# A change to a kernel

A Trainium2 kernel in raw Bass. Each change is traced through the code before it is run; then its result is given, and at the end why.

## The inputs

From the reference program:

~~~python
D_MODEL = 1024
BATCH = 1
SEQ = 1024
DEPTH = 1
DEC_BATCH = 8
DEC_SEQ = 1
PAST_LEN = 8192
PAGE_SIZE = 128
GDN_HEAD_DIM = 128
GDN_WIDTH = D_MODEL // 2
GDN_HEADS = GDN_WIDTH // GDN_HEAD_DIM
GDN_CHUNK = 64
CONV_WIDTH = 4
S5_CH_PER_GROUP = 16
S5_WIDTH = D_MODEL - GDN_WIDTH
S5_GROUPS = S5_WIDTH // S5_CH_PER_GROUP
S5_STATE = 64
MIX_WIDTH = GDN_WIDTH + S5_WIDTH
QKV_WIDTH = 3 * GDN_WIDTH
IN_COLS = QKV_WIDTH + GDN_WIDTH + 2 * GDN_HEADS + S5_WIDTH
N_EXPERTS = 16
N_EXPERT_GROUPS = 4
EXPERTS_PER_GROUP = N_EXPERTS // N_EXPERT_GROUPS
TOP_K = 2
D_EXPERT = 256
NORM_EPS = 1e-6
kernel_name = 'hymba_gdn_s5_grouped_moe_step'
~~~

The reference program's inputs, by name, type and shape:

~~~text
x_prompt: float32 [1, 1024, 1024]
x_sample: float32 [8, 1, 1024]
c_prompt: float32 [1, 1024]
c_sample: float32 [8, 1024]
state_conv: float32 [1, 8, 3, 1536]
state_gdn: float32 [1, 8, 4, 128, 128]
state_s5_re: float32 [1, 8, 32, 64]
state_s5_im: float32 [1, 8, 32, 64]
norm1_g: float32 [1, 1024]
norm2_g: float32 [1, 1024]
w_ada: float32 [1, 1024, 6144]
b_ada: float32 [1, 6144]
w_in: float32 [1, 1024, 2568]
conv_w: float32 [1, 4, 1536]
a_log: float32 [1, 4]
dt_bias: float32 [1, 4]
gdn_norm_g: float32 [1, 128]
s5_lambda_re: float32 [1, 32, 64]
s5_lambda_im: float32 [1, 32, 64]
s5_log_dt: float32 [1, 32]
s5_b_re: float32 [1, 32, 64, 16]
s5_b_im: float32 [1, 32, 64, 16]
s5_c_re: float32 [1, 32, 16, 64]
s5_c_im: float32 [1, 32, 16, 64]
s5_d: float32 [1, 512]
s5_glu_w: float32 [1, 512, 512]
s5_glu_b: float32 [1, 512]
s5_norm_g: float32 [1, 512]
w_out: float32 [1, 1024, 1024]
w_router: float32 [1024, 16]
b_router: float32 [16]
w_gate: float32 [1, 16, 1024, 256]
w_up: float32 [1, 16, 1024, 256]
w_down: float32 [1, 16, 256, 1024]
final_g: float32 [1024]
~~~

## The kernel

This version passes the check below. Parts that the changes do not touch are left out, as marked.

~~~python
from contextlib import ExitStack
import concourse.bass as bass
from concourse import mybir
ALU = mybir.AluOpType
ACT = mybir.ActivationFunctionType
AX = mybir.AxisListType
F32 = mybir.dt.float32
I32 = mybir.dt.int32
U32 = mybir.dt.uint32
P = 128
D = 1024
KD = D // P
SEQ = 1024
NT = SEQ // P
DEC = 8
T = SEQ + DEC
HEADS = 4
GW = 512
# ... lines 19 to 22 left out
CH = 16
# ... lines 24 to 28 left out
EXPERTS = 16
# ... lines 30 to 35 left out
        self.sem, self.at, self.n = sem, at, 0
    def did(self, ins, name=None):
        ins.then_inc(self.sem, 1)
        self.n += 1
        if name is not None:
            self.at[name] = self.n
    def wait(self, eng, name):
        eng.wait_ge(self.sem, self.at.get(name, 1))
    def drain(self, eng):
        if self.n:
            eng.wait_ge(self.sem, self.n)
def emit(nc, A, O, marks):
# ... lines 48 to 54 left out
    with ctx:
        sb = lambda name, shape, dt=F32: ctx.enter_context(nc.sbuf_tensor(name, shape, dt))
        ps = [ctx.enter_context(nc.psum_tensor(f"bank{i}", [P, 512], F32)) for i in range(8)]
        ident = sb("ident", [P, P])
# ... lines 59 to 63 left out
        small = sb("small", [P, 64])
        cT = sb("cT", [P, KD, 9])
        B_ADA, N1G, N2G, CONVW, GNG, SNG = 0, 48, 56, 64, 112, 113
        def bc(ap, shape, axis=2):
            return ap.unsqueeze(axis).to_broadcast(shape)
# ... lines 69 to 85 left out
        V = msb("V", [P, GROUPS, LAGS, CH])
        Vd_room = msb("Vd", [P, GW])
        Vd = Vd_room[0:DEC, :]
        NG = 8
# ... lines 90 to 188 left out
        MOST = -(-((2 * T + EXPERTS * (SLICE - 1)) // SLICE + LANES - 1) // LANES)
# ... lines 190 to 192 left out
        with nc.Block() as block:
            @block.sync
            def _(sp):
# ... lines 196 to 215 left out
                def s5_constants():
                    sp.dma_start(hp[:, 0, :], A["dt_bias"][0:1, :].to_broadcast([P, HEADS])).then_inc(hp_land, 16)
                    sp.dma_start(hp[:, 1, :], A["a_log"][0:1, :].to_broadcast([P, HEADS])).then_inc(hp_land, 16)
# ... lines 219 to 221 left out
                    sp.dma_start(dtl[:, :], s5["log_dt"].unsqueeze(0).to_broadcast([P, GROUPS])).then_inc(s5_land, 16)
# ... lines 223 to 231 left out
                def zero_rows(lo, hi):
                    for n in range(lo, hi):
                        sp.dma_start(ys_d[n * 2 * P:(n + 1) * 2 * P, :].rearrange("(p a) (h c) -> p (a h) c", p=P, h=2),
                                     Z[:, NT, :].unsqueeze(1).to_broadcast([P, 4, 512])).then_inc(zland, 16)
# ... lines 236 to 268 left out
            def _(t):
# ... lines 270 to 324 left out
                lo, hi = range(4), range(4, KD)
# ... lines 326 to 665 left out
            def _(v):
# ... lines 667 to 673 left out
                def inverse_rms(lo, hi, name):
                    act.wait(v, f"ss{hi - 1}")
# ... lines 676 to 725 left out
                def tt(out, x, y, op, name=None, wait=True):
                    if wait:
                        dve.drain(v)
                    dve.did(v.tensor_tensor(out, x, y, op), name)
# ... lines 730 to 917 left out
        t3 = lambda name, shape: s3.enter_context(nc.sbuf_tensor(name, shape, F32))
        dec = t3("dec", [P, 256])
# ... lines 920 to 927 left out
        h2_d = dram("h2_d", (T, D))
# ... lines 929 to 932 left out
        S = XS[:, 512:1024].rearrange("p (h n) -> p h n", h=HEADS)
# ... lines 934 to 959 left out
        with nc.Block() as block:
# ... lines 961 to 979 left out
            def _(g):
# ... lines 981 to 1022 left out
                for c in range(2, NT):
                    diagonal(c)
                    h = c - 2
                    if h < HEADS:
# ... lines 1027 to 1029 left out
                        for half_ in range(2):
                            if half_:
                                pe.wait(g, f"outer{h}_0")
# ... lines 1033 to 1038 left out
            def _(t):
# ... lines 1040 to 1086 left out
                def decode_outer(h, half_):
                    pool.wait(t, f"Um{h}_{half_}")
                    if h or half_:
                        dve.wait(t, f"Sd{h}_0" if half_ else f"Sd{h - 1}_1")
# ... lines 1091 to 1378 left out
        t4 = lambda name, shape: s4.enter_context(nc.sbuf_tensor(name, shape, F32))
        yy = t4("yy", [P, 4 * T + 9 * GW])
# ... lines 1381 to 1383 left out
        t4 = lambda name, shape: s4a.enter_context(nc.sbuf_tensor(name, shape, F32))
# ... lines 1385 to 1418 left out
        with nc.Block() as block:
# ... lines 1420 to 1465 left out
            def _(t):
# ... lines 1467 to 1485 left out
                def turn_ada(q):
                    act.wait(t, f"ada_row{q}")
                    act.wait(t, f"x1_{min(q + 1, 3)}")
# ... lines 1489 to 1494 left out
                for q in range(4):
# ... lines 1496 to 1517 left out
                    if q > 0:
                        act.wait(t, f"x1_{q - 1}")
                    if q > 1:
                        dve.wait(t, f"mod{q - 2}")
                    lo, hi = q * NG, (q + 1) * NG
# ... lines 1523 to 1567 left out
            def _(a):
                for q in range(4):
# ... lines 1570 to 1576 left out
                    if q > 0:
                        pe.wait(a, f"x1_{q - 1}")
# ... lines 1579 to 1584 left out
                    pe.wait(a, f"x1_{q}")
# ... lines 1586 to 1593 left out
                    for bnk in range(2):
                        c0 = (q * NG + 4 * bnk) * CH
# ... lines 1596 to 1605 left out
                def tt(out, x, y, op, name=None, wait=True):
                    if wait:
                        dve.drain(v)
                    dve.did(v.tensor_tensor(out, x, y, op), name)
# ... lines 1610 to 1678 left out
        X2 = sb("X2", [P, 9, D])
# ... lines 1680 to 1687 left out
        t6 = lambda name, shape, dt=F32: s6.enter_context(nc.sbuf_tensor(name, shape, dt))
        H2 = t6("H2", [P, 9, D])
# ... lines 1690 to 1695 left out
        def glu_sync(sp):
            sp.dma_start(glu_w, A["s5_glu_w"][0].rearrange("(k p) n -> p k n", p=P)).then_inc(g_land, 16)
            sp.dma_start(glu_b, A["s5_glu_b"][0:1, :].to_broadcast([P, GW])).then_inc(g_land, 16)
            sp.dma_start(w_out[:, :, :], A["w_out"][0].rearrange("(k p) n -> p k n", p=P)).then_inc(land6, 16)
            sp.dma_start(X2[:, 0:NT, :], A["x_prompt"][0].rearrange("(i p) d -> p i d", p=P)).then_inc(land6, 16)
            sp.dma_start(X2[0:DEC, NT, :], A["x_sample"].rearrange("b o d -> (b o) d")).then_inc(land6, 16)
            for n in range(2):
                sp.dma_start(w_r[:, :, n, :], A["w_router"].rearrange("(k p) e -> p k e", p=P)).then_inc(rland, 16)
            sp.dma_start(b_r[:, :], A["b_router"].unsqueeze(0).to_broadcast([P, EXPERTS])).then_inc(rland, 16)
# ... lines 1705 to 1766 left out
        def glu_vector(v):
            def scaled(r):
                lo, hi = (0, 6, 9)[r:r + 2]
# ... lines 1770 to 1775 left out
            def evict(i):
# ... lines 1777 to 1779 left out
                gdve.did(v.tensor_tensor(dst, ps[4 + i % 2][:, :].rearrange("p (k n) -> p k n", k=4)[:, :, 0:n],
                                         bc(vecT[:, SNG:SNG + 4], [P, 4, n]), ALU.mult), f"oT{i}")
            def mean(r):
                lo, hi = (0, 6, 9)[r:r + 2]
                gact.wait(v, f"ss{hi - 1}")
                gdve.did(v.tensor_scalar(small[:, 10 + lo:10 + hi], small[:, lo:hi], 1.0 / GW, EPS, ALU.mult, ALU.add), f"ms{r}")
            dve.did(v.tensor_scalar(A2[:, :, :], modT[:, SC2:SC2 + 8, :], 1.0, None, ALU.add))
            dve.drain(v)
            dve.did(v.tensor_tensor(A2[:, :, :], A2[:, :, :], bc(vecT[:, N2G:N2G + 8], [P, 8, 9]), ALU.mult), "A2")
# ... lines 1789 to 1815 left out
        rowsP = V[:, :, :, :].rearrange("p g k c -> p (g k c)")[:, 0:3 * D].rearrange("p (n d) -> p n d", n=3)
        rowsD = Yt[0:DEC, :, :].rearrange("p i n -> p (i n)")[:, 0:3 * D].rearrange("p (n d) -> p n d", n=3)
        r6 = room(small_room[:, :])
        A2 = r6(P, KD, 9)
        w_r, lg_part = r6(P, KD, 2, EXPERTS), r6(P, P)
        pos_n = Yt[:, 8, 2 * KD * EXPERTS:2 * KD * EXPERTS + P]
        w_rg = Yt[:, 8, 0:2 * KD * EXPERTS].rearrange("p (k n e) -> p k n e", k=KD, n=2)
        shift_lg = r6(P, EXPERTS)
        pick16, pick_dec = r6(P, EXPERTS), r6(P, DEC)
        h2T = V[:, :, :, :].rearrange("p g k c -> p (g k c)")[:, 3 * D:4 * D].rearrange("p (k n) -> p k n", k=KD)
        EE = [P, 9, EXPERTS]
        BUFS = 3
        wgu = hw[:, :, 0:(BUFS + 1) * 2 * FE].rearrange("p k (b n) -> p b k n", b=BUFS + 1)
        wdn = yy[:, 0:(BUFS + 1) * 2 * D].rearrange("p (b k n) -> p b k n", b=BUFS + 1, k=2)
# ... lines 1830 to 1841 left out
        ids, spot = r6(P, 9).bitcast(I32), r6(P, 9, 2).bitcast(U32)
        h2_out = sem("h2_out")
        lg, sel, oh1, oh2 = (r6(*EE) for _ in range(4))
        cnt, before = r6(*EE), r6(P, 10, EXPERTS)
        mk, tmp = r6(*EE), r6(*EE)
        ebase = r6(P, EXPERTS)
        pair = r6(P, 36, 3)
        pmax = r6(P, 36, 2)
        gsum, gtop = r6(P, 9, 4), r6(P, 9, 4)
        col = r6(P, 8, 9)
        rank_e = r6(P, 16)
        S2_ = MOST + 1
        sidx = r6(P, S2_, EXPERTS)
        cmp_ = r6(P, S2_, EXPERTS)
        ex = r6(P, 5, EXPERTS)
        el, blk = r6(P, S2_), r6(P, S2_)
        listed_at = r6(P, S2_).bitcast(I32)
        row_in = r6(P, 1)
        e_row, q_row = r6(1, LANES, S2_), r6(1, LANES, S2_)
        n_row, n_off = r6(1, BUFS, S2_), r6(1, BUFS)
        valid = r6(P, 1)
# ... lines 1863 to 1869 stand in the diff
        pe, act, dve, pool = steps("s6_pe"), steps("s6_act"), steps("s6_dve"), steps("s6_pool")
        GT1, SH2, SC2, GT2 = 16, 24, 32, 40
        moe_room = room(H2[:, :, :].rearrange("p i d -> p (i d)"))
        xin = [moe_room(P, D) for p in range(2)]
        xT = [moe_room(P, KD, P) for p in range(2)]
        sg = [moe_room(P, FE) for p in range(2)]
        hh_ = [moe_room(P, FE) for p in range(2)]
# ... lines 1877 to 1884 stand in the diff
        y_half, xT_half, silu_set = sem("y_half"), sem("xT_half"), sem("silu_set")
        xT_ps, xT_sb, gu_ps, silu_sb, h_sb, aT_ps, aT_sb, dn_ps, y_sb = (sem(n) for n in (
            "xT_ps", "xT_sb", "gu_ps", "silu_sb", "h_sb", "aT_ps", "aT_sb", "dn_ps", "y_sb"))
        ids_v, ys_v = (x.rearrange("(s p) d -> s p d", p=P) for x in (ids_d, ys_d))
        def tiles(eng, body, tail):
# ... lines 1890 to 1899 left out
        yn, gt2P, fg = vrows[:, 0:2 * D].rearrange("p (b d) -> p b d", b=2), vrows[:, 2 * D:3 * D], vrows[:, 3 * D:4 * D]
        gt2D = Yt[0:DEC, :, :].rearrange("p i n -> p (i n)")[:, 3 * D:4 * D]
        wide = hw[:, :, :].rearrange("p k t -> p (k t)")
        sq8 = wide[:, 0:2 * D].rearrange("p (b d) -> p b d", b=2)
        sqj = wide[:, 2 * D:3 * D]
        diag = wide[:, 3 * D:3 * D + 512].rearrange("p (b j n) -> p b j n", b=2, j=2)
        YA = 6
        ya = [wide[:, 2 * (n + 2) * D:2 * (n + 3) * D].rearrange("p (j d) -> p j d", j=2) for n in range(YA)]
        fland, ygot, y_fin = sem("fland"), [sem(f"ygot{n}") for n in range(YA)], [sem(f"y_fin{n}") for n in range(2)]
        fpe, fact, fdve = steps("s8_pe"), steps("s8_act"), steps("s8_dve")
        def moe_sync(sp):
            dve.wait(sp, "slots")
            for e in range(BUFS, EXPERTS):
                done = sp.value_load(exp_t[0:1, e - BUFS:e - BUFS + 1], min_val=1, max_val=MOST)
# ... lines 1914 to 1933 stand in the diff
                for b in range(BUFS):
# ... lines 1935 to 1941 stand in the diff
                if s > 0:
                    weights(s, dn_in, 5, 16, dn_ready)
            def tail(s):
# ... lines 1945 to 1955 stand in the diff
            return 0 if s == 0 else eng.value_load(slot_t[0:1, s, 1:2], min_val=0, max_val=BUFS - 1)
        def gate_up_copy(eng, copy, n, s):
            b = second(eng, s)
            if s == 0:
                eng.wait_ge(gu_in[0], 33)
            else:
                eng.wait_ge(gu_ready, s)
                eng.wait_ge(gu_ps, s)
            copy(wgu[:, BUFS, 4 * n:4 * n + 4, :], wgu[:, bass.ds(b, 1), 4 * n:4 * n + 4, :].rearrange("p o k n -> p (o k) n")).then_inc(gu_two[n], 1)
        def down_copy(eng, copy, n, s):
# ... lines 1966 to 1968 left out
            else:
                eng.wait_ge(dn_ready, s)
                eng.wait_ge(dn_ps, s)
            copy(wdn[:, BUFS, n, :], wdn[:, bass.ds(b, 1), n, :].rearrange("p o n -> p (o n)")).then_inc(dn_two[n], 1)
        def moe_tensor(t):
            def buffers(s):
                first = 0 if s == 0 else t.value_load(slot_t[0:1, s, 0:1], min_val=0, max_val=BUFS - 1)
                return first, BUFS
            def transposes(s):
                p = s % 2
                t.wait_ge(x_in[p], 16 * (s // 2 + 1))
                if s > 0:
                    t.wait_ge(xT_sb, s)
                for k in range(KD):
                    mm = t.transpose(ps[k // 4][:, (k % 4) * P:(k % 4 + 1) * P], xin[p][:, k * P:(k + 1) * P], ident[:, :])
# ... lines 1984 to 1989 left out
            def gate_up(s, bufs):
# ... lines 1991 to 1998 left out
                for k in range(KD):
                    if k % 4 == 0:
                        t.wait_ge(gu_two[k // 4], s + 1)
                    for j in range(LANES):
                        lane = slice(j * SLICE, (j + 1) * SLICE)
                        mm = t.matmul(ps[2 + p][lane, :], xT[p][:, k, lane], wgu[:, bass.ds(bufs[j], 1), k, :].rearrange("p o n -> p (o n)"),
                                      start=(k == 0), stop=(k == KD - 1))
                mm.then_inc(gu_ps, 1)
            def down(s, bufs):
# ... lines 2008 to 2016 left out
                for half_ in range(2):
                    for k in range(2):
                        for j in range(LANES):
                            lane = slice(j * SLICE, (j + 1) * SLICE)
                            mm = t.matmul(ps[5 + half_][lane, :], aT[s % 2][:, k, lane],
                                          wdn[:, bass.ds(bufs[j], 1), k, half_ * 512:(half_ + 1) * 512].rearrange("p o n -> p (o n)"),
                                          start=(k == 0), stop=(k == 1))
                mm.then_inc(dn_ps, 1)
# ... lines 2025 to 2031 left out
                elif s == 0:
                    dve.wait(t, "slots")
# ... lines 2034 to 2044 stand in the diff
            def out(s):
                p = s % 2
                a.wait_ge(dn_ps, s + 1)
# ... lines 2048 to 2050 left out
                a.activation(yo[p][:, 512:D], ps[6][:, :], ACT.Copy).then_inc(y_sb, 1)
# ... lines 2052 to 2054 left out
            def body(s):
# ... lines 2056 to 2059 left out
                gate_up_copy(a, copy, 0, s + 1)
                a.activation(sg[p][:, :], ps[2 + p][:, 0:FE], ACT.Silu).then_inc(silu_sb, 1)
                down_copy(a, copy, 0, s)
                if s > 0:
                    out(s - 1)
            def tail(s):
                out(s)
                for p in range(2):
# ... lines 2068 to 2075 stand in the diff
            dve.wait(a, "slots")
            tiles(a, body, tail)
        def moe_vector(v, positions):
# ... lines 2079 to 2086 left out
            def a_copy(s):
                v.wait_ge(aT_ps, s + 1)
                if s >= 2:
                    v.wait_ge(dn_ps, s - 1)
                v.tensor_copy(aT[s % 2][:, :, :].rearrange("p k n -> p (k n)"), ps[4][:, 0:FE]).then_inc(aT_sb, 1)
# ... lines 2092 to 2098 stand in the diff
                    dve.wait(v, "slots")
                else:
                    a_copy(s - 1)
                gate_up_copy(v, v.tensor_copy, 1, s + 1)
# ... lines 2103 to 2108 left out
            tiles(v, body, a_copy)
        def tt(v, out, x, y, op, name=None):
            dve.drain(v)
            dve.did(v.tensor_tensor(out, x, y, op), name)
# ... lines 2113 to 2115 left out
        def slices(v):
# ... lines 2117 to 2125 left out
            tt(v, cmp_[:, :, :], bc(upto, SS, 1), sidx[:, :, :], ALU.is_le)
            dve.drain(v)
            dve.did(v.tensor_reduce(el[:, :], cmp_[:, :, :], AX.X, ALU.add), "el")
            tt(v, cmp_[:, :, :], cmp_[:, :, :], bc(left, SS, 1), ALU.mult)
            dve.drain(v)
            dve.did(v.tensor_reduce(blk[:, :], cmp_[:, :, :], AX.X, ALU.add))
            tt(v, blk[:, :], blk[:, :], sidx[:, :, 0], ALU.add)
            ts(v, blk[:, :], blk[:, :], float(BLOCKS * LANES - 1), float(SLICE), ALU.min, ALU.mult)
# ... lines 2134 to 2139 stand in the diff
            ts(v, q_row, e_row, 1.0 / BUFS, 0.5 / BUFS - 0.5, ALU.mult, ALU.add)
            ts(v, q_row, q_row, ROUND, -ROUND, ALU.add, ALU.add)
            dve.drain(v)
# ... lines 2143 to 2147 left out
            tt(v, n_row, bc(q_row[:, 0, :], [1, BUFS, S2_], 1), bc(n_off, [1, BUFS, S2_]), ALU.add)
# ... lines 2149 to 2165 left out
        def fin_gpsimd(g):
            dve.wait(g, "pos")
            g.wait_ge(y_done, 1)
            for i in range(9):
# ... lines 2170 to 2172 left out
                for j in range(2):
                    g.indirect_dma_start(ya[i % YA][0:n, j, :], None, ys_d, bass.IndirectOffsetOnAxis(ap=pos[0:n, i, j:j + 1], axis=0)).then_inc(ygot[i % YA], 16)
        def fin_tensor(t):
            for half_ in range(2):
                for k in range(4):
                    t.matmul(ps[2 + half_][:, k * P:(k + 1) * P], modT[:, GT2 + 4 * half_ + k, 0:1].to_broadcast([P, P]), ident[:, :], start=True, stop=True)
# ... lines 2179 to 2193 left out
        def fin_scalar(a):
# ... lines 2195 to 2207 left out
            for i in range(10):
                if i < 9:
# ... lines 2210 to 2212 left out
                    fact.did(a.activation(sqj[0:n, :], X2[0:n, i, :], ACT.Square, accum_out=small[0:n, i:i + 1]), f"ss{i}")
                    if i + 2 < 9:
                        diagonals(i + 2)
                if 1 <= i < 10:
                    n = P if i - 1 < NT else DEC
                    fdve.wait(a, f"ms{i - 1}")
                    fact.did(a.activation(small[0:n, 9 + i:10 + i], small[0:n, 9 + i:10 + i], ACT.Sqrt), f"rms{i - 1}")
        def fin_vector(v):
            fact.wait(v, "gt2")
            v.wait_ge(fland, 16)
            for i in range(11):
                if i < 9:
# ... lines 2225 to 2232 left out
                    fdve.did(v.tensor_tensor(X2[0:n, i, :], X2[0:n, i, :], mix, ALU.add), f"x{i}")
                if 1 <= i < 10:
                    m = P if i - 1 < NT else DEC
                    fact.wait(v, f"ss{i - 1}")
                    fdve.did(v.tensor_scalar(small[0:m, 9 + i:10 + i], small[0:m, i - 1:i], 1.0 / D, EPS, ALU.mult, ALU.add), f"ms{i - 1}")
                if 2 <= i < 11:
                    m = P if i - 2 < NT else DEC
                    fact.wait(v, f"rms{i - 2}")
                    fdve.did(v.reciprocal(small[0:m, 18 + i:19 + i], small[0:m, 8 + i:9 + i]))
# ... lines 2242 to 2245 left out
                    fdve.did(v.scalar_tensor_tensor(out=yn[0:m, j % 2, :], in0=X2[0:m, j, :], scalar=small[0:m, 20 + j:21 + j], in1=fg[0:m, :],
                                                   op0=ALU.mult, op1=ALU.mult), f"yn{j}")
        with nc.Block() as block:
            @block.sync
            def _(sp):
# ... lines 2251 to 2254 left out
                for i in ORDER:
                    n = P if i < NT else DEC
                    if i == ORDER[5]:
                        pe.wait(sp, f"mix{ORDER[4]}_1")
                        load_gate_up(sp, 0)
                    elif i == ORDER[8]:
# ... lines 2261 to 2264 left out
                    sp.dma_start(h2_d[i * P:i * P + n, :], H2[0:n, i, :]).then_inc(h2_out, 16)
                    if i == NT:
                        load_down(sp, 2)
                pe.wait(sp, f"lg{ORDER[8]}")
                sp.dma_start(fg, A["final_g"].unsqueeze(0).to_broadcast([P, D])).then_inc(fland, 16)
# ... lines 2270 to 2272 left out
            def _(g):
# ... lines 2274 to 2284 left out
                pool.did(g.memset(lg[:, :, :], 0.5))
                pool.did(g.memset(valid[:, :], 0.0))
                pool.did(g.memset(before[:, 0, :], 0.0))
# ... lines 2288 to 2300 left out
                pool.did(g.iota(ids, pattern=[[P, 9]], base=0, channel_multiplier=1))
                pool.did(g.iota(ebase[:, :], pattern=[[REGION * P, EXPERTS]], base=0, channel_multiplier=0,
                                allow_small_or_imprecise_dtypes=True))
                pool.drain(g)
                pool.did(g.affine_select(out=upx[:, :], in_=upx[:, :], compare_op=ALU.is_gt, fill=0.0, base=0,
                                         pattern=[[1, P]], channel_multiplier=-1), "consts")
# ... lines 2307 to 2324 stand in the diff
                rows = X2 if i < NT else H2
                dve.wait(t, f"x1_{i}" if i < NT else f"H2_{i}")
                if i != ORDER[0]:
                    act.wait(t, f"h2T{ORDER[ORDER.index(i) - 1]}")
                for k in range(KD):
                    mm = t.transpose(ps[4 + k // 4][:, (k % 4) * P:(k % 4) * P + n], rows[0:n, i, k * P:(k + 1) * P], ident[0:n, 0:n])
# ... lines 2331 to 2337 stand in the diff
                        dve.wait(t, f"lgr{prev}")
                    else:
                        act.wait(t, f"lg{prev}")
                else:
                    act.wait(t, "rowD4")
                    dve.wait(t, "w_rg")
                wr = w_rg if i < NT else w_r
                for k in range(KD):
                    j = 32 * (k % 4)
                    mm = t.matmul(ps[6][j:j + 32, 0:n], wr[:, k, :, :].rearrange("p n e -> p (n e)"), h2T[:, k, 0:n], start=(k < 4), stop=(k >= 4))
                pe.did(mm, f"lgp{i}")
            def shift(t):
                act.wait(t, "rowD5")
                for k in range(KD):
                    mm = t.matmul(ps[7][:, 0:EXPERTS], modT[:, SH2 + k, 0:1].to_broadcast([P, P]), w_r[:, k, 0, :], start=(k == 0), stop=(k == KD - 1))
# ... lines 2353 to 2359 stand in the diff
                dve.wait(t, f"cnt{r}")
                if r > 0:
                    dve.wait(t, f"pos{r - 1}")
                t.matmul(ps[7][:, 0:(hi - lo) * EXPERTS], upx[:, :], cnt[:, lo:hi, :].rearrange("p i e -> p (i e)"), start=True, stop=False)
                pe.did(t.matmul(ps[7][:, 0:(hi - lo) * EXPERTS], ones_m[:, :], before[:, at:at + hi - lo, :].rearrange("p i e -> p (i e)"), start=False, stop=True), f"ranks{r}")
            @block.tensor
            def _(t):
# ... lines 2367 to 2382 left out
                for a, i in enumerate(ORDER):
                    for half_ in range(2):
                        b, cols = 2 * (a % 2) + half_, slice(half_ * 512, (half_ + 1) * 512)
                        if a >= 2:
                            dve.wait(t, f"mix{ORDER[a - 2]}_{half_}")
                        for k in range(KD):
# ... lines 2389 to 2393 left out
                            if a in BESIDE and (half_, k) == (0, 3):
                                route_T(t, BESIDE[a])
                                if a >= 6:
                                    ranks(t, a - 6)
                            if a in BESIDE and (half_, k) == ((1, 1) if a > 1 else (1, 6)):
                                logits(t, BESIDE[a])
                            if a == 1 and half_ == 1 and k in (3, 4):
                                (shift(t) if k == 3 else route(t, BESIDE[a]))
                            if a == 4 and (half_, k) == (1, 5):
                                route_T(t, NT)
                            if a == 5 and half_ == 0 and k in (0, 2):
                                (route if k == 0 else logits)(t, NT)
# ... lines 2406 to 2408 left out
                        if half_ == 0 and a >= 2 and a in BESIDE:
                            route(t, BESIDE[a])
                    if i == NT:
# ... lines 2412 to 2427 stand in the diff
            @block.scalar
            def _(a):
# ... lines 2430 to 2433 left out
                def route_copy(i):
                    n = P if i < NT else DEC
                    pe.wait(a, f"h2T{i}")
                    for half_ in range(2):
                        act.did(a.activation(h2T[:, 4 * half_:4 * half_ + 4, 0:n],
                                             ps[4 + half_][:, :].rearrange("p (k n) -> p k n", k=4)[:, :, 0:n], ACT.Copy), f"h2T{i}")
                def scores(i):
# ... lines 2441 to 2446 stand in the diff
                    else:
                        pe.wait(a, f"lg{i}")
                        act.did(a.activation(lg[0:n, i, :], ps[6][0:n, 256:256 + EXPERTS], ACT.Sigmoid), f"lg{i}")
                pool.wait(a, "consts")
                for at, i in enumerate(ORDER):
# ... lines 2452 to 2455 left out
                    if i == NT:
                        for half_ in range(2):
                            pe.wait(a, f"part{half_}")
# ... lines 2459 to 2470 stand in the diff
                            decode_row(4)
                            decode_row(5)
                        scores(BESIDE[at + 1])
                    if i == NT:
                        route_copy(i)
                        scores(i)
# ... lines 2477 to 2479 left out
            def _(v):
# ... lines 2481 to 2485 left out
                dve.did(v.tensor_tensor(w_rg[:, :, :, :].rearrange("p k n e -> p k (n e)"), w_r[:, :, :, :].rearrange("p k n e -> p k (n e)"),
                                        bc(A2[:, :, 0], [P, KD, 2 * EXPERTS]), ALU.mult), "w_rg")
                dve.did(v.memset(ex[:, 3, :], 1.0))
                def raw_logits(i):
                    pe.wait(v, f"lg{i}")
                    dve.did(v.scalar_tensor_tensor(out=lg[:, i, :], in0=ps[6][:, 256:256 + EXPERTS], scalar=small[:, 20 + i:21 + i], in1=shift_lg[:, :],
                                                   op0=ALU.mult, op1=ALU.add), f"lgr{i}")
                def choose(r):
                    lo, hi = ROUTED[r][0], ROUTED[r][-1] + 1
                    n, g = hi - lo, 4 * (hi - lo)
                    act.wait(v, f"lg{hi - 1}")
                    shape, one, two = [P, n, EXPERTS], oh1[:, lo:hi, :], oh2[:, lo:hi, :]
                    sl, m_ = sel[:, lo:hi, :], mk[:, lo:hi, :]
                    pr, pm = pair[:, 0:g, :], pmax[:, 0:g, :]
                    gs_, gt_ = gsum[:, 0:n, :], gtop[:, 0:n, :]
                    dve.did(v.tensor_tensor(sl, lg[:, lo:hi, :], bc(b_r[:, :], shape, 1), ALU.add))
                    x4 = sl.rearrange("p i (g a b) -> p (i g) a b", a=2, b=2)
                    dve.drain(v)
                    dve.did(v.tensor_tensor(pm, x4[:, :, :, 0], x4[:, :, :, 1], ALU.max))
                    dve.did(v.tensor_tensor(pr[:, :, 0:2], x4[:, :, :, 0], x4[:, :, :, 1], ALU.add))
                    tt(v, pr[:, :, 2], pm[:, :, 0], pm[:, :, 1], ALU.add)
                    dve.drain(v)
                    dve.did(v.tensor_reduce(gs_.rearrange("p i g -> p (i g)"), pr, AX.X, ALU.max))
                    dve.drain(v)
                    c0, c1 = col[:, 0, 0:n], col[:, 1, 0:n]
                    dve.did(v.tensor_reduce(c0, gs_, AX.X, ALU.max))
                    tt(v, gt_, gs_, bc(c0, [P, n, 4]), ALU.is_equal)
                    tt(v, gt_, gt_, bc(rank_e[:, 12:16], [P, n, 4], 1), ALU.mult)
                    dve.drain(v)
                    dve.did(v.tensor_reduce(c0, gt_, AX.X, ALU.max))
                    tt(v, gt_, gt_, bc(c0, [P, n, 4]), ALU.is_equal)
                    dve.drain(v)
                    dve.did(v.tensor_scalar(gt_, gt_, 1e30, -1e30, ALU.mult, ALU.add))
                    tt(v, sl.rearrange("p i (g r) -> p (i g) r", r=4), sl.rearrange("p i (g r) -> p (i g) r", r=4),
                       gt_.rearrange("p i g -> p (i g)").unsqueeze(2).to_broadcast([P, g, 4]), ALU.add)
                    for oh in (one, two):
                        dve.drain(v)
                        dve.did(v.tensor_reduce(c1, sl, AX.X, ALU.max))
                        tt(v, m_, sl, bc(c1, shape), ALU.is_equal)
                        tt(v, m_, m_, bc(rank_e[:, :], shape, 1), ALU.mult)
                        dve.drain(v)
                        dve.did(v.tensor_reduce(c1, m_, AX.X, ALU.max))
                        tt(v, oh, m_, bc(c1, shape), ALU.is_equal)
                        if oh is one:
                            dve.drain(v)
                            dve.did(v.scalar_tensor_tensor(out=sl, in0=oh, scalar=-2e30, in1=sl, op0=ALU.mult, op1=ALU.add))
                    tt(v, cnt[:, lo:hi, :], one, two, ALU.add)
                    if hi == 9:
                        dve.drain(v)
                        dve.did(v.tensor_scalar(cnt[:, NT, :], cnt[:, NT, :], valid[:, :], None, ALU.mult))
                    for x in range(n):
                        tt(v, before[:, PLACE[r] + x + 1, :], before[:, PLACE[r] + x, :], cnt[:, lo + x, :], ALU.add, f"cnt{r}")
                def place(r):
                    lo, hi = ROUTED[r][0], ROUTED[r][-1] + 1
                    n = hi - lo
                    shape, m_, t_ = [P, n, EXPERTS], mk[:, lo:hi, :], tmp[:, lo:hi, :]
                    pe.wait(v, f"ranks{r}")
                    dve.did(v.tensor_tensor(t_, ps[7][:, 0:n * EXPERTS].rearrange("p (i e) -> p i e", e=EXPERTS), bc(ebase[:, :], shape, 1), ALU.add))
                    for j, oh in enumerate((oh1, oh2)):
                        tt(v, m_, oh[:, lo:hi, :], t_, ALU.mult)
                        dve.drain(v)
# ... lines 2547 to 2552 stand in the diff
                    for half_ in range(2):
                        b, c0 = 2 * (at % 2) + half_, half_ * 512
                        if at == 1 and half_ == 1:
# ... lines 2556 to 2558 left out
                        if at in BESIDE and half_ == 1:
                            raw_logits(BESIDE[at])
                        if half_ == 0 and at in (5, 6, 7):
# ... lines 2562 to 2596 stand in the diff
                    dve.did(v.tensor_tensor(ex[:, 2, :], ex[:, 1, :], ex[:, 0, :], ALU.subtract))
                    dve.drain(v)
                    dve.did(v.scalar_tensor_tensor(out=ex[:, 2, :], in0=ex[:, 2, :], scalar=float(SLICE), in1=ebase[:, :], op0=ALU.mult, op1=ALU.subtract))
                    tt(v, sel[:, :, :], tmp[:, :, :], bc(ex[:, 2, :], EE, 1), ALU.add)
                    for n, oh in enumerate((oh1, oh2)):
                        tt(v, mk[:, :, :], oh[:, :, :], sel[:, :, :], ALU.mult)
                        dve.drain(v)
                        dve.did(v.tensor_reduce(col[:, 5 + n, :], mk[:, :, :], AX.X, ALU.add))
                    dve.drain(v)
                    dve.did(v.tensor_copy(pos[:, :, :], col[:, 5:7, :].rearrange("p n i -> p i n")), "pos")
                    for n, oh in enumerate((oh1, oh2)):
                        tt(v, tmp[:, :, :], oh[:, :, :], lg[:, :, :], ALU.mult)
                        dve.drain(v)
                        dve.did(v.tensor_reduce(col[:, 2 + n, :], tmp[:, :, :], AX.X, ALU.add))
                    tt(v, col[:, 4, :], col[:, 2, :], col[:, 3, :], ALU.add)
                    dve.drain(v)
                    dve.did(v.reciprocal(col[:, 4, :], col[:, 4, :]))
                    for n in range(2):
                        tt(v, combine[:, :, n], col[:, 2 + n, :], col[:, 4, :], ALU.mult, "combine")
# ... lines 2616 to 2622 left out
_OUTS = [("y_p", (1, SEQ, D)), ("y_s", (DEC, 1, D)), ("conv_p", (1, 1, CW - 1, QKV)), ("gdn_p", (1, 1, HEADS, P, P)),
# ... lines 2624 to 2627 left out
    for _ in range(2):
# ... lines 2629 to 2642 left out
~~~

## The check

Each version is built for the chip and then run in the instruction-level simulator with its race detector on. The run must end, and the outputs must be finite and agree with the reference within bounds. A version can fail by a data race, a semaphore race, a deadlock, NaN or inf, wrong values, a read of memory that it has not written, or a refusal by the build. The simulator fills memory that was never written with NaN and refuses most reads of bytes that still belong to an earlier tile. The race detector takes semaphore waits and drains, with what follows from them, as order. Queue order serves between TensorE's matmuls and transposes, except in the row-tile case below; on another engine it does not order a compute instruction's write after an earlier compute instruction's read, whatever the distance. It also counts as data races, when nothing orders them, two engines on one PSUM bank and 32-partition quadrant, reads included; two matmuls from different row tiles of one tiling mode into one bank and quadrant; and two Pool instructions in which different Q7 cores both read or both write the same 16 partitions, the cores being counted from each operand's start partition. A wait on an engine's compute instruction covers its earlier compute instructions. Most reads of SBUF or PSUM bytes last written under another tensor's name are refused, padding included.

## Change 1, to the kernel above

~~~diff
--- before.py
+++ after.py
@@ -1863,7 +1863,8 @@
         upx = r6(P, P)
         ones_m = r6(P, P)
         ORDER = (0, 1, 2, NT, 3, 4, 5, 6, 7)
-        ROUTED, PLACE = ((0, 1, 2), (NT,), (3, 4), (5, 6), (7,)), (0, 3, 4, 6, 8)
+        ROUTED, PLACE = ((0, 1, 2), (NT,), (3, 4), (5, 6, 7)), (0, 3, 4, 6)
+        END = ORDER[8]
         BESIDE = {at: ORDER[at - 1 if at != 4 else 2] for at in range(1, 9) if at != 3}
         dec_part = H2[:, 7, :]
         scat = sem("scat")
@@ -1877,8 +1878,8 @@
         aT = [moe_room(P, 2, P) for p in range(2)]
         yo = [moe_room(P, D) for p in range(2)]
         who = [r6(P, 1).bitcast(I32) for p in range(2)]
-        ids_f, who_f = r6(P, 1), r6(P, 1)
-        hit = cmp_[:, :, :].rearrange("p s e -> p (s e)")[:, 0:2 * P].rearrange("p (j n) -> p j n", j=2)
+        ids_f = r6(P, 9)
+        hit = yy[:, 6 * D:6 * D + 18 * P].rearrange("p (i n) -> p i n", n=P)
         y_done = sem("y_done")
         who_in = [sem(f"who_in{p}") for p in range(2)]
         x_in, y_out = ([sem(f"{n}{p}") for p in range(2)] for n in ("x_in", "y_out"))
@@ -1914,20 +1915,22 @@
                 sp.wait_ge(gu_ps, done)
                 load_gate_up(sp, e)
                 if e > BUFS:
-                    sp.wait_ge(dn_ps, before)
+                    sp.wait_ge(dn_ps, free)
                     load_down(sp, e - 1)
-                before = done
-            sp.wait_ge(dn_ps, before)
+                free = done
+            sp.wait_ge(dn_ps, free)
             load_down(sp, EXPERTS - 1)
-        def moe_gpsimd(g):
+        def moe_gpsimd(g, scatter):
             def list_in(s):
                 if s >= 2:
                     g.wait_ge(x_in[s % 2], 16 * (s // 2))
                 g.indirect_dma_start(who[s % 2][:, :], None, ids_d, bass.IndirectOffsetOnAxis(ap=listed_at[:, s:s + 1], axis=0)).then_inc(who_in[s % 2], 16)
             def rows_in(s):
-                g.wait_ge(who_in[s % 2], 16 * (s // 2 + 1))
                 if s >= 2:
+                    g.wait_ge(who_in[s % 2], 16 * (s // 2))
                     g.wait_ge(xT_ps, s - 1)
+                else:
+                    dve.wait(g, f"who{s}")
                 g.indirect_dma_start(xin[s % 2][:, :], None, h2_d, bass.IndirectOffsetOnAxis(ap=who[s % 2][:, 0:1], axis=0)).then_inc(x_in[s % 2], 16)
             def weights(s, landed, first, unit, ready):
                 need = [g.value_load(slot_t[0:1, s, first + b:first + b + 1], min_val=1, max_val=unit * -(-EXPERTS // BUFS) + 1) for b in range(BUFS)]
@@ -1935,7 +1938,8 @@
                     g.wait_ge(landed[b], need[b])
                 g.sem_inc(ready, 1)
             def body(s):
-                rows_in(s + 1)
+                if s > 0:
+                    rows_in(s + 1)
                 if s + 2 <= MOST:
                     list_in(s + 2)
                 weights(s + 1, gu_in, 2, 32, gu_ready)
@@ -1945,11 +1949,11 @@
                 weights(s, dn_in, 5, 16, dn_ready)
                 g.wait_ge(x_in[(s + 1) % 2], 16 * ((s + 1) // 2 + 1))
             g.wait_ge(h2_out, 16 * 9)
-            dve.wait(g, "who")
-            g.indirect_dma_start(xin[0][:, :], None, h2_d, bass.IndirectOffsetOnAxis(ap=who[0][:, 0:1], axis=0)).then_inc(x_in[0], 16)
+            rows_in(0)
+            scatter(3)
+            rows_in(1)
             g.wait_ge(scat, 16 * 18)
             dve.wait(g, "listed")
-            list_in(1)
             dve.wait(g, "slots")
             tiles(g, body, tail)
         def second(eng, s):
@@ -2034,11 +2038,17 @@
             def tail(s):
                 act_transposes(s)
                 down(s, buffers(s))
+            dve.wait(t, "listed")
+            pe.did(t.matmul(ps[6][:, 0:P], blk[:, 1:2].to_broadcast([P, P]), ident[:, :], start=True, stop=True), "row1")
             for j in range(LANES):
-                if j == 0:
-                    dve.wait(t, "el")
                 mm = t.matmul(ps[5][0:1, P + j * S2_:P + (j + 1) * S2_], ident[:, j * SLICE:j * SLICE + 1], el[:, :], start=True, stop=True)
             pe.did(mm, "e_rows")
+            dve.wait(t, "hit1")
+            for j in range(2):
+                for i in range(9):
+                    n = P if i < NT else DEC
+                    mm = t.matmul(ps[4][:, 0:1], hit[0:n, 9 * j + i, :], ids_f[0:n, i:i + 1], start=(j == 0 and i == 0), stop=(j == 1 and i == 8))
+            pe.did(mm, "who1")
             transposes(0)
             tiles(t, body, tail)
         def moe_scalar(a):
@@ -2068,8 +2078,8 @@
                     a.wait_ge(y_out[p], 16 * ((s + 2 - p) // 2))
                 a.activation(sg[0][:, 0:1], sg[0][:, 0:1], ACT.Copy).then_inc(y_done, 1)
             copy = lambda out, in_: a.activation(out, in_, ACT.Copy)
-            dve.wait(a, "el")
-            gate_up_copy(a, copy, 0, 0)
+            for n in range(2):
+                gate_up_copy(a, copy, n, 0)
             a.wait_ge(h2_out, 16 * 9)
             a.activation(sg[1][:, 0:1], ident[:, 0:1], ACT.Silu).then_inc(silu_set, 1)
             a.wait_ge(silu_set, 1)
@@ -2092,7 +2102,11 @@
             def body(s):
                 p = s % 2
                 if s == 0:
-                    gate_up_copy(v, v.tensor_copy, 1, 0)
+                    pe.wait(v, "row1")
+                    for j in range(2):
+                        dve.did(v.tensor_tensor(hit[:, 9 * j:9 * j + 9, :], bc(ps[6][:, 0:P], [P, 9, P], 1), bc(col[:, 5 + j, :], [P, 9, P]), ALU.is_equal), "hit1")
+                    pe.wait(v, "who1")
+                    dve.did(v.tensor_copy(who[1][:, :], ps[4][:, 0:1]), "who1")
                     x_copy(0)
                     expert_rows(v)
                     positions()
@@ -2134,6 +2148,7 @@
             ts(v, blk[:, :], blk[:, :], row_in[:, 0:1], None, ALU.add, None)
             dve.drain(v)
             dve.did(v.tensor_copy(listed_at[:, :], blk[:, :]), "listed")
+            dve.drain(v)
         def expert_rows(v):
             pe.wait(v, "e_rows")
             dve.did(v.tensor_scalar(e_row[:, :, :].rearrange("p j s -> p (j s)"), ps[5][0:1, P:P + LANES * S2_], float(EXPERTS - 1), None, ALU.min))
@@ -2307,18 +2322,16 @@
                 g.wait_ge(ids_clear, 16)
                 dve.wait(g, "w_rg")
                 pool.did(g.iota(pos_n[:, :], pattern=[[1, P]], base=0, channel_multiplier=0, allow_small_or_imprecise_dtypes=True))
-                pool.did(g.tensor_copy(ids_f[:, :], ids[:, ORDER[8]:ORDER[8] + 1]), "numbers")
-                for r, tiles in enumerate(ROUTED):
-                    if r == 4:
-                        g.wait_ge(scat, 16 * 16)
-                        g.dma_start(who[0][:, :], ids_v[0]).then_inc(who_in[0], 16)
-                        g.wait_ge(who_in[0], 16)
+                pool.did(g.tensor_copy(ids_f[:, :], ids[:, :]), "numbers")
+                def scatter(r):
                     dve.wait(g, f"pos{r}")
-                    for i in tiles:
+                    for i in ROUTED[r]:
                         n = P if i < NT else DEC
                         for j in range(2):
                             g.indirect_dma_start(ids_d, bass.IndirectOffsetOnAxis(ap=spot[0:n, i, j:j + 1], axis=0), ids[0:n, i:i + 1], None).then_inc(scat, 16)
-                moe_gpsimd(g)
+                for r in range(3):
+                    scatter(r)
+                moe_gpsimd(g, scatter)
                 fin_gpsimd(g)
             def route_T(t, i):
                 n = P if i < NT else DEC
@@ -2331,7 +2344,8 @@
                 pe.did(mm, f"h2T{i}")
             def route(t, i):
                 n = P if i < NT else DEC
-                act.wait(t, f"h2T{i}")
+                if i != END:
+                    act.wait(t, f"h2T{i}")
                 if i != ORDER[0]:
                     prev = ORDER[ORDER.index(i) - 1]
                     if prev < NT:
@@ -2353,7 +2367,8 @@
                 pe.did(mm, "shift")
             def logits(t, i):
                 n = P if i < NT else DEC
-                act.wait(t, f"lgp{i}")
+                if i != END:
+                    act.wait(t, f"lgp{i}")
                 pe.did(t.matmul(ps[6][0:n, 256:256 + EXPERTS], lg_part[:, 0:n], pick16[:, :], start=True, stop=True), f"lg{i}")
             def ranks(t, r):
                 lo, hi, at = ROUTED[r][0], ROUTED[r][-1] + 1, PLACE[r]
@@ -2412,16 +2427,29 @@
                         for half_ in range(2):
                             act.wait(t, f"part{half_}")
                             pe.did(t.matmul(ps[2 * (a % 2) + half_][0:DEC, :], pick_dec[:, :], dec_part[:, half_ * 512:(half_ + 1) * 512], start=True, stop=True), f"mix{i}_{half_}")
+                for half_ in range(2):
+                    dve.wait(t, f"x1_{END}" if half_ else f"x1_{END}_0")
+                    if half_ == 0:
+                        act.wait(t, f"h2T{ORDER[7]}")
+                    for k in range(4):
+                        mm = t.transpose(ps[4 + half_][:, k * P:(k + 1) * P], X2[:, END, (4 * half_ + k) * P:(4 * half_ + k + 1) * P], ident[:, :])
+                    pe.did(mm, f"h2T{END}_{half_}")
+                dve.wait(t, f"h2T{END}")
+                route(t, END)
+                dve.wait(t, f"lgp{END}")
+                logits(t, END)
+                pool.wait(t, "numbers")
+                dve.wait(t, "hit_2")
+                def numbers(t, i, first, last):
+                    n = P if i < NT else DEC
+                    return t.matmul(ps[4][:, 0:1], hit[0:n, i, :], ids_f[0:n, i:i + 1], start=first, stop=last)
+                for i in (0, 1, 2, NT, 3, 4):
+                    numbers(t, i, i == 0, False)
                 ranks(t, 3)
-                route_T(t, ORDER[8])
-                route(t, ORDER[8])
-                logits(t, ORDER[8])
-                ranks(t, 4)
                 pe.did(t.matmul(ps[5][:, 0:EXPERTS], ones_m[:, :], before[:, 9, :], start=True, stop=True), "total")
-                dve.wait(t, "hit")
-                pool.wait(t, "numbers")
-                for j in range(2):
-                    mm = t.matmul(ps[4][:, 0:1], hit[:, j, :], ids_f[:, :], start=(j == 0), stop=(j == 1))
+                dve.wait(t, "hit_3")
+                for i in ROUTED[3]:
+                    mm = numbers(t, i, False, i == ROUTED[3][-1])
                 pe.did(mm, "who")
                 moe_tensor(t)
                 fin_tensor(t)
@@ -2441,6 +2469,8 @@
                     n = P if i < NT else DEC
                     pe.wait(a, f"lgp{i}")
                     act.did(a.activation(lg_part[:, 0:n], ps[6][:, 0:n], ACT.Copy), f"lgp{i}")
+                    if i == ORDER[7]:
+                        return
                     if i < NT:
                         dve.wait(a, f"lgr{i}")
                         act.did(a.activation(lg[:, i, :], lg[:, i, :], ACT.Sigmoid), f"lg{i}")
@@ -2459,12 +2489,12 @@
                             act.did(a.activation(dec_part[:, half_ * 512:(half_ + 1) * 512], ps[2 * (at % 2) + half_][:, :], ACT.Copy), f"part{half_}")
                     dve.wait(a, f"x1_{i}")
                     act.did(a.activation(H2[0:n, i, :], X2[0:n, i, :], ACT.Square, accum_out=small[0:n, i:i + 1]), f"ss{i}")
-                    if at == 8:
-                        route_copy(i)
                     dve.wait(a, f"ms{i}")
                     act.did(a.activation(small[0:n, 10 + i:11 + i], small[0:n, 10 + i:11 + i], ACT.Sqrt), f"rms{i}")
                     if at == 8:
-                        scores(i)
+                        act.did(a.activation(dec[:, 0:1], ident[:, 0:1], ACT.Sigmoid))
+                        dve.wait(a, f"lgr{i}")
+                        act.did(a.activation(lg[:, ORDER[7]:END + 1, :], lg[:, ORDER[7]:END + 1, :], ACT.Sigmoid), f"lg{i}")
                     elif at + 1 in BESIDE:
                         route_copy(BESIDE[at + 1])
                         if at == 0:
@@ -2547,6 +2577,13 @@
                         dve.did(v.tensor_reduce(col[:, 5 + j, lo:hi], m_, AX.X, ALU.add))
                     dve.drain(v)
                     dve.did(v.tensor_copy(spot[:, lo:hi, :], col[:, 5:7, lo:hi].rearrange("p n i -> p i n")), f"pos{r}")
+                def first_hits(r):
+                    lo, hi = ROUTED[r][0], ROUTED[r][-1] + 1
+                    n = hi - lo
+                    dve.drain(v)
+                    dve.did(v.tensor_tensor(col[:, 7, lo:hi], col[:, 5, lo:hi], col[:, 6, lo:hi], ALU.min))
+                    dve.drain(v)
+                    dve.did(v.tensor_tensor(hit[:, lo:hi, :], bc(pos_n[:, :], [P, n, P], 1), bc(col[:, 7, lo:hi], [P, n, P]), ALU.is_equal), f"hit_{r}")
                 for at, i in enumerate(ORDER):
                     n = P if i < NT else DEC
                     row = rowsP if i < NT else rowsD
@@ -2562,35 +2599,40 @@
                             choose(at - 5)
                         if (at, half_) in ((6, 1), (7, 1), (8, 0)):
                             place(at - 6)
-                        if (at, half_) == (8, 1):
-                            choose(3)
+                        if (at, half_) == (7, 1):
+                            pool.wait(v, "numbers")
+                            first_hits(0)
+                            first_hits(1)
+                        if (at, half_) == (8, 0):
+                            first_hits(2)
                         pe.wait(v, f"mix{i}_{half_}")
                         dve.did(v.tensor_tensor(H2[0:n, i, c0:c0 + 512], ps[b][0:n, :], row[0:n, 0, c0:c0 + 512], ALU.mult), f"mix{i}_{half_}")
-                    tt(v, X2[0:n, i, :], X2[0:n, i, :], H2[0:n, i, :], ALU.add, f"x1_{i}")
-                    if at == 8:
-                        place(3)
+                        if i == END:
+                            tt(v, X2[:, i, c0:c0 + 512], X2[:, i, c0:c0 + 512], H2[:, i, c0:c0 + 512], ALU.add, f"x1_{i}" if half_ else f"x1_{i}_0")
+                    if i == END:
+                        for half_ in range(2):
+                            pe.wait(v, f"h2T{i}_{half_}")
+                            dve.did(v.tensor_copy(h2T[:, 4 * half_:4 * half_ + 4, :], ps[4 + half_][:, :].rearrange("p (k n) -> p k n", k=4)), f"h2T{i}")
+                    else:
+                        tt(v, X2[0:n, i, :], X2[0:n, i, :], H2[0:n, i, :], ALU.add, f"x1_{i}")
                     act.wait(v, f"ss{i}")
                     dve.did(v.tensor_scalar(small[0:n, 10 + i:11 + i], small[0:n, i:i + 1], 1.0 / D, EPS, ALU.mult, ALU.add), f"ms{i}")
                     act.wait(v, f"rms{i}")
                     dve.did(v.reciprocal(small[0:n, 20 + i:21 + i], small[0:n, 10 + i:11 + i]))
                     dve.drain(v)
-                    if at == 8:
+                    if i == END:
+                        pe.wait(v, f"lgp{i}")
+                        dve.did(v.tensor_copy(lg_part[:, :], ps[6][:, 0:P]), f"lgp{i}")
                         raw_logits(i)
-                        choose(4)
                     dve.did(v.scalar_tensor_tensor(out=H2[0:n, i, :], in0=X2[0:n, i, :], scalar=small[0:n, 20 + i:21 + i], in1=row[0:n, 1, :],
                                                    op0=ALU.mult, op1=ALU.mult))
-                    if at == 8:
-                        place(4)
-                        pool.wait(v, "numbers")
-                        for j in range(2):
-                            dve.did(v.tensor_scalar(hit[:, j, :], pos_n[:, :], col[:, 5 + j, i:i + 1], None, ALU.is_equal), "hit")
+                    if i == END:
+                        choose(3)
                     tt(v, H2[0:n, i, :], H2[0:n, i, :], row[0:n, 2, :], ALU.add, f"H2_{i}")
-                v.wait_ge(who_in[0], 16)
-                dve.did(v.tensor_copy(who_f[:, :], who[0][:, :]))
+                place(3)
+                first_hits(3)
                 pe.wait(v, "who")
-                tt(v, who_f[:, :], who_f[:, :], ps[4][:, 0:1], ALU.add)
-                dve.drain(v)
-                dve.did(v.tensor_copy(who[0][:, :], who_f[:, :]), "who")
+                dve.did(v.tensor_copy(who[0][:, :], ps[4][:, 0:1]), "who0")
                 slices(v)
                 def positions():
                     dve.drain(v)
~~~

### Trace

1. The hunks, in order.
 - `ROUTED`/`PLACE` merge tiles 5, 6, 7 into group 3; `END` is tile 7.
 - `ids_f` grows to 9 columns and `who_f` goes. `hit` moves from `cmp_` to `yy` columns 6144 to 8447.
 - `before` becomes `free` in the sync loop. `moe_gpsimd` takes `scatter`; `rows_in` waits on `who0`/`who1` for s < 2, and `list_in(1)` goes.
 - PE gains `row1` (bank 6) and `who1` (bank 4); `e_rows` waits on `listed`.
 - ACT makes both first gate-up copies and loses its wait on `el`. DVE builds `hit1` and `who1`.
 - `slices` gains a drain. The Pool scatter loop is split.
 - `route`/`logits` skip the ACT waits for `END`. The PE tail transposes tile 7 by halves and runs `numbers`.
 - ACT drops tile 7's copies, defers the sigmoid of tile 6, and writes `dec[:, 0:1]`.
 - DVE gains `first_hits`, tile 7's copies, and later `choose(3)`/`place(3)`.

2. Groups. `choose(at-5)` gives 0, 1, 2 at at = 5, 6, 7; `place(at-6)` gives 0, 1, 2. PE runs `ranks(0..2)` at a = 6, 7, 8, then `ranks(3)`. `PLACE[3]` = 6, so `choose(3)` writes `before` rows 7, 8, 9 and `total` reads row 9. The rank matmul reads rows 6 to 8. Three tiles fill 48 columns of bank 7. Is bank 7 still being read? `ranks(3)` waits on `pos2`, after DVE's read of it. That order holds.

3. Does `choose(3)` see tile 6's scores? `scores(6)` returns before its sigmoid. `raw_logits(6)` runs on DVE at (8, 1). ACT waits on `lgr7`, later on DVE, then applies the sigmoid to `lg[:, 6:8, :]` as `lg7`. `choose(3)` waits on `lg7`. `lg6` is not needed by `route(7)`, which waits on `lgr6`.

4. Tile 7 on PE. `x1_7_0` marks the first half of X2 and `x1_7` the second. PE writes bank 4 after `act.wait(t, h2T6)`, whose mark is the later half copy, so both banks are free. DVE overwrites `h2T` after `h2T7_0`, a transpose behind `route(6)`; PE completes in order. `lg_part` is overwritten after `lgp7`, behind `logits(6)`. `route(7)` writes bank 6 after `lgr6`, and ACT's `lgp6` read was awaited by `logits(6)`. `logits(7)` waits on DVE's `lgp7` before writing bank 6 again. No cycle arises: DVE waits for mix7_1, issued before every transpose that needs DVE.

5. Who makes `hit` before PE reads it? At (7, 1), `place(1)` precedes `first_hits(0)` and `(1)`; at (8, 0), `place(2)` precedes `first_hits(2)`. Each drains first. `hit_2` covers tiles 0, 1, 2, 8, 3, 4; `hit_3` covers 5 to 7. `pool.wait(v, "numbers")` covers `pos_n`; PE waits on it for `ids_f`. The bank 4 group starts at i = 0 and stops at i = 7; bank 7 and 5 matmuls between leave its written bits alone. The Trainium skill on PSUM says `first_mm` clears only its own bank and quadrants. PE waited for DVE's `h2T7`, the last reader of bank 4. Tile NT uses 8 rows, but its matmul starts at partition 0 like the others, so no second row tile exists.

6. Is one comparison with the minimum enough? List 0 is positions 0 to 127. The two chosen experts differ, and `ebase` puts expert 0 lowest, so a position below 128 is the smaller of the two. Each position matches at most one token, so the sum is its id; an unused position gives 0. The former sum onto `ids_d` also needs the cleared value to be 0.

7. List 1. `blk[:, 1:2]` broadcast against the identity puts blk[n] in column n on every partition. DVE compares it with `col` 5 and 6 over [P, 9, P], one PSUM input and one SBUF input, which is legal. Eighteen matmuls give `who[1]`. `positions()` rewrites `col` only afterwards. Banks: bank 6's last DVE read precedes `listed`; `down` writes bank 6 after PE waited on `hit1`. Bank 4 is next written by `act_transposes(0)`, which needs work of `body(0)` that DVE does after its `who1` copy; the wait itself is left out.

8. `hit` shares bytes with `wdn` slot 3, columns 6144 to 8191. Can `down_copy` overwrite it during the `who1` matmuls? On both engines `gate_up_copy(..., 1)` comes first and waits `gu_ps` ≥ 1. That increment is on a matmul behind `who1`. Loads fill slots 0 to 2, below 6144. The end, 8448, is within 4·1032 + 9·512 = 8736. Whether a left-out line uses the stretch from 8192 up cannot be seen.

9. Pool counts. Scatters number (3 + 1 + 2 + 3)·2 = 18, matching `16 * 18`. `rows_in(0)` brings `x_in[0]` to 16, `rows_in(1)` brings `x_in[1]` to 16. `body(0)` does `list_in(2)`: waits `x_in[0]` ≥ 16, raises `who_in[0]` to 16. `body(1)` runs `rows_in(2)`, waiting 16·1. For s = 3 it is 16 on `who_in[1]`, for s = 4 it is 32. `who1` does not depend on anything that Pool issues behind `rows_in(1)`, so `rows_in(1)` cannot lock. `h2_out` at 144 protects the H2 bytes under `xin`.

10. ACT's first copies. `gu_two[1]` gets 1 from ACT, then DVE's increments. Can these mix? DVE's s = 1 copy waits `gu_ps` ≥ 1, after PE's wait `gu_two[1]` ≥ 1, so they are ordered. The lost `el` wait guarded slot 3 of `wgu` against earlier readers of `hw`; ACT has already waited `ms7` and `lgr7`, behind the last mix. The source is covered by `gu_in[0]` ≥ 33.

11. DVE same-engine order. `choose(3)` now sits between H2's two operations, and `tt` drains before the add. `place(3)` starts on `ranks3`, and its tmp rows 5 to 7 have no earlier user. The new drain in `slices` closes `listed_at`.

12. `dec[:, 0:1]` is a new ACT write to a tensor entered on stack `s3`. Whether `s3` is still open here is left out, as is the size of `small_room`, which must give 7 more words. If `s3` were closed, the write could hit another tensor's bytes. No printed line shows that.

13. The ordering, counts and banks all close. The riskiest visible access is `hit` under `wdn` slot 3, closed by `eng.wait_ge(gu_ps, s)` with s = 1 ahead of every `down_copy`. The remaining doubt is the `dec` write and unseen room sizes. The forecast is a pass.

Verdict before the run: it passes the check (chance of passing: 69 in 100).

### Result

The version failed with a data race.

~~~text
RaceCondition: Single-core race (core 0)
WRITE(dec) without proper synchronization with prior op READ(H2) that updates h2_out to 96, but this WRITE only waited on h2_out >= 0. The prior op is SDMA packets on HWDGE queue of SP (qSPDynamicHW) engines 0,1,2,3,4,5,6,7,8,9,10,11,12,13,14,15 (#217 on engine 0).
Prior Instruction I-5332 :  SP DMACopy wait:S[s6_dve]>=78 out=[dt.float32@h2_d_set+524288:[[1024, 128], [1, 1024]]] in=[dt.float32@H2_set+4096:[[9216, 128], [1, 1024]]] queue=qSPDynamicHW mode=Copy oob_is_err=True cce_op=AluOpType.bypass single_packet=False ant_dge_precooked=True  update:S[h2_out]+=16
Current Instruction I-12549 : ACT Activation out=[dt.float32@dec_set:[[256, 128], [1, 1]]] in=[dt.float32@ident_set:[[128, 128], [1, 1]], 0, 1, 0] func=ActivationFunctionType.Sigmoid  update:S[s6_act]++1
~~~

## Trying a fix

Step 12 named this `dec[:, 0:1]` write; the message shows its bytes under `H2`, where the tile 4 store (`h2_out` to 96) still reads. The dummy Sigmoid needs live, idle scratch: `small[0:n, i:i+1]`, whose only printed reader, `ms7`, ACT has awaited.

~~~diff
--- before.py
+++ after.py
@@ -2493,5 +2493,5 @@
                     act.did(a.activation(small[0:n, 10 + i:11 + i], small[0:n, 10 + i:11 + i], ACT.Sqrt), f"rms{i}")
                     if at == 8:
-                        act.did(a.activation(dec[:, 0:1], ident[:, 0:1], ACT.Sigmoid))
+                        act.did(a.activation(small[0:n, i:i + 1], ident[:, 0:1], ACT.Sigmoid))
                         dve.wait(a, f"lgr{i}")
                         act.did(a.activation(lg[:, ORDER[7]:END + 1, :], lg[:, ORDER[7]:END + 1, :], ACT.Sigmoid), f"lg{i}")
~~~

The write now goes to a live tensor. Column 7 of `small` held tile 7's sum of squares, which DVE consumed before `ms7`; the next printed writer is `fin_scalar`, behind many waits. Counts and room sizes stay as they were. The remaining risk is a second fault that this race hid, above all in the new `hit` bytes of `yy` or the first-slice handover, where some lines are left out. A pass is more likely than not. Chance of passing: 72 in 100.

The patched version passed the check.

The pass confirms that `dec` as target was the fault; the patched version was not run on a chip. The patch cures it by moving the write, adds no wait and gives up nothing of the change. The cause's "whose only printed reader, `ms7`" is too wide: `mean` and `fin_vector` also read column 7 of `small`. `mean` belongs to the earlier GLU step, and `fin_vector` reads it after `fin_scalar` has rewritten it.

## Why change 1 failed

The message gives the rule: a compute instruction's write needs a wait that covers an earlier read of the same bytes by a DMA on SP's queue. The Trainium skill on DMA says that only the full completion count shows a DMA's data to have landed, so a wait that covers that count gives this order. Before the change no printed ACT line wrote to `dec` here. On a chip, a DMA that had not yet read the shared bytes would carry the sigmoid value into `h2_d`; its early issue makes that likely rare (not run).

The trace in hindsight. Step 12 is where the forecast failed. It picked out the right write and then set the point aside because no printed line showed the closing of `s3`. Step 13 is false where it says that the ordering closes: nothing orders the `dec` write after the store of tile 4. It ranked `hit` under `wdn` as the riskiest visible access and forecast a pass.

The printed code gave a strong hint. Lasting tensors such as `small`, `ident` and `X2` come from `sb` on `ctx`, while `t3`, `t4` and `t6` each use their own stack, which serves a purpose mainly if each is closed in turn. No printed line of this phase uses `dec` in the passing kernel, and the new result is read nowhere. The next question was whether ACT had waited on `h2_out` before that write; the printed lines show that wait only later, in `moe_scalar`.

Step 9's remark that `h2_out` at 144 protects H2 covers `xin` only, not this earlier write. The sum of seven extra words in step 12 is right. The patched version uses a live tensor whose value ACT knows to be consumed.

To carry over. When a change adds a throwaway write, such as an activation whose result nobody reads, check which stack owns its target and whether an earlier phase's name may now lie over live bytes. Then check that no live value there is lost and that the write is ordered after every earlier access to those bytes, DMA reads included.
